# A change to a kernel

A Trainium2 kernel in raw Bass. Each change is traced through the code before it is run; then its result is given, and at the end why.

## The inputs

From the reference program:

~~~python
D_MODEL = 1024
BATCH = 1
SEQ = 512
DEPTH = 2
N_MIXERS = 3
N_A = len(range(0, DEPTH, N_MIXERS))
N_B = len(range(1, DEPTH, N_MIXERS))
N_C = len(range(2, DEPTH, N_MIXERS))
N_SUBLAYERS = 3
N_MOD = 3
CONV_WIDTH = 31
N_HEADS = 16
HEAD_DIM = D_MODEL // N_HEADS
Q_BLOCK = 128
POOL_WINDOWS = (2, 4, 8, 16)
POOL_GROUPS = len(POOL_WINDOWS)
POOL_GROUP_DIM = D_MODEL // POOL_GROUPS
D_FF = ((8 * D_MODEL // 3 + 127) // 128) * 128
EPS = 1e-6
kernel_name = "hybrid_conv_stickbreak_pool_macaron"
_drawn_inputs = setup_inputs
def setup_inputs(seed: int = 0) -> dict:
    key = jax.random.key(seed)
    ks = jax.random.split(key, 26)
    n = lambda k, shape, s: jax.random.normal(k, shape, jnp.float32) * s
    D, F, G = D_MODEL, D_FF, POOL_GROUP_DIM
    return {
        "x": n(ks[0], (BATCH, SEQ, D), 1.0),
        "c": n(ks[1], (BATCH, D), 1.0),
        "cond_w": n(ks[2], (D, D), D ** -0.5),
        "cond_b": n(ks[3], (D,), 0.02),
        "ada_w": n(ks[4], (DEPTH, D, N_SUBLAYERS * N_MOD * D), 0.1 * D ** -0.5),
        "ada_b": n(ks[5], (DEPTH, N_SUBLAYERS * N_MOD * D), 0.02),
        "norm_g": 1.0 + n(ks[6], (DEPTH, N_SUBLAYERS, D), 0.02),
        "ffn_w1": n(ks[7], (DEPTH, 2, D, F), D ** -0.5),
        "ffn_w3": n(ks[8], (DEPTH, 2, D, F), D ** -0.5),
        "ffn_w2": n(ks[9], (DEPTH, 2, F, D), F ** -0.5),
        "a_w_in": n(ks[10], (N_A, D, 2 * D), D ** -0.5),
        "a_b_in": n(ks[11], (N_A, 2 * D), 0.02),
        "a_dw": n(ks[12], (N_A, CONV_WIDTH, D), CONV_WIDTH ** -0.5),
        "a_dw_b": n(ks[13], (N_A, D), 0.02),
        "a_ln_g": 1.0 + n(ks[14], (N_A, D), 0.02),
        "a_ln_b": n(ks[15], (N_A, D), 0.02),
        "a_w_out": n(ks[16], (N_A, D, D), D ** -0.5),
        "a_b_out": n(ks[17], (N_A, D), 0.02),
        "b_w_qkv": n(ks[18], (N_B, D, 3 * D), D ** -0.5),
        "b_q_g": 1.0 + n(ks[19], (N_B, HEAD_DIM), 0.02),
        "b_k_g": 1.0 + n(ks[20], (N_B, HEAD_DIM), 0.02),
        "b_w_o": n(ks[21], (N_B, D, D), D ** -0.5),
        "p_w": n(ks[22], (N_C, POOL_GROUPS, G, G), G ** -0.5),
        "p_b": n(ks[23], (N_C, POOL_GROUPS, G), 0.02),
        "p_scale": 1.0 + n(ks[24], (N_C, D), 0.1),
    }
def setup_inputs(seed=0):
    import zlib
    import numpy as np
    out = dict(_drawn_inputs(seed))
    spreads = {}
    factors = {'cond_b': 8.0,
     'a_b_in': 4.394,
     'a_ln_g': 4.194,
     'a_ln_b': 4.71,
     'a_b_out': 2.816,
     'b_q_g': 8.0,
     'b_k_g': 22.63}
    for name, (base, spread) in spreads.items():
        noise = np.random.default_rng([zlib.crc32(name.encode()), seed]).standard_normal(out[name].shape)
        drawn = base * np.exp(spread * noise) if base else spread * noise
        out[name] = __import__('jax').numpy.asarray(drawn.astype(out[name].dtype))
    for name, factor in factors.items():
        out[name] = (out[name] * factor).astype(out[name].dtype)
    return out
~~~

## The kernel

This version passes the check below. Parts that the changes do not touch are left out, as marked.

~~~python
from contextlib import ExitStack
import numpy as np
import concourse.bass as bass
# ... lines 4 to 9 stand in the diff
S = 512
D = 1024
F = 2816
KD = D // P
KF = F // P
HF = KF // 2
W = 31
TP = [8] * 6 + [11, 16]
TG = [9] * 6 + [6, 3]
TV = [31 - p - g for p, g in zip(TP, TG)]
NPROD = 8
HEADS = 16
HD = D // HEADS
# ... lines 23 to 28 stand in the diff
NFFN = 4
PIECE = [slice(512, 1280), slice(0, 512)]
QL = S + (S - P) + P + (S - 2 * P)
N_UP = [0, 50, 88, 142]
# ... lines 33 to 40 left out
for _name, _n in (("norm_g", 6 * KD), ("ada_b", 2 * 9 * KD), ("cond_b", KD), ("c", KD), ("b_in", 2 * KD),
                  ("dw_b", KD), ("ln_g", KD), ("ln_b", KD), ("b_out", KD), ("qk_g", 2)):
# ... lines 43 to 51 left out
def trunk(nc, x_in, up_in, down_in, mix_in, ada_in, vec_in, dw_in, con_in, ind_in, sel_in, out):
    ctx = ExitStack()
    with ctx:
        def sb(name, shape, dt=F32):
            return ctx.enter_context(nc.sbuf_tensor(name, shape, dt))
        def sem(name):
            return ctx.enter_context(nc.semaphore(name))
        x = sb("x", [P, KD, S])
        h_hi = sb("h_hi", [P, KD, S], F32R)
        h_lo = sb("h_lo", [P, KD, S], F32R)
        act_tmp = sb("act_tmp", [P, 2, S])
        with nc.sbuf_tensor("sq_tmp", [P, 2, S], F32) as sq_tmp:
            pass
        parts = sb("parts", [P, 2, S], F32R)
        ss = sb("ss", [P, S])
# ... lines 67 to 75 left out
        e_pre = sb("e_pre", [P, KD])
        e_col = sb("e_col", [P, KD])
        gs = sb("gs", [P, KD])
        gb = sb("gb", [P, KD])
# ... lines 80 to 85 stand in the diff
        wsp = [w0, None]
        with ExitStack() as scope:
            def ov(name, shape, dt=F32):
                return scope.enter_context(nc.sbuf_tensor(name, shape, dt))
# ... lines 90 to 92 left out
            g_hi = ov("g_hi", [P, KF, S], F32R)
            g_lo = ov("g_lo", [P, KF, S], F32R)
# ... lines 95 to 97 left out
        with ExitStack() as scope:
            ov("pad_b", [P, 4 * SLAB])
            v = ov("v", [P, KD, S])
            u = ov("u", [P, 2, S + W - 1])
            u_hi = ov("u_hi", [P, 2, S + W - 1], F32R)
            u_lo = ov("u_lo", [P, 2, S + W - 1], F32R)
            v_odd = ov("v_odd", [P, S])
            v_pool = ov("v_pool", [P, 2, S])
            v_sum = ov("v_sum", [P, S])
            prod = ov("prod", [P, NPROD, S])
# ... lines 108 to 110 left out
            dw_lo = ov("dw_lo", [P, KD, W])
        with ExitStack() as scope:
            qk_s = ov("qk_s", [P, 2, 4, S], F32R)
            sp_hi = ov("sp_hi", [P, QL], F32R)
# ... lines 115 to 126 stand in the diff
            sel = ov("sel", [32, KD, P], F32R)
            y = ov("y", [32, 4, S])
            y_hi = ov("y_hi", [32, S], F32R)
            y_lo = ov("y_lo", [32, S], F32R)
# ... lines 131 to 133 left out
        ps = ctx.enter_context(nc.psum_tensor("ps", [P, 8, S], F32))
        pair = [[ps[:, 0, :], ps[:, 1, :]], [ps[:, 2, :], ps[:, 3, :]]]
        down_ps = [ps[:, 4, :], ps[:, 5, :]]
        row = ps[:, 6, :]
        ada_ps = ps[:, 7, 0:8]
        mean_row = ps[:, 7, :]
        zps = ps[:, :, :].rearrange("p b s -> p (b s)")
# ... lines 141 to 150 left out
        lo_done = sem("lo_done")
        slab_done = sem("slab_done")
# ... lines 153 to 205 left out
        ind_done = sem("ind_done")
        yv_done = sem("yv_done")
        ysq_done = sem("ysq_done")
        yn_step = sem("yn_step")
# ... lines 210 to 228 stand in the diff
        block = ctx.enter_context(nc.Block())
        def vcol(name, i, n=1):
            return vec[:, VEC[name] + i:VEC[name] + i + n]
        def mod(layer, sub, which, i=0, n=KD):
            at = ((layer * 3 + sub) * 3 + which) * KD + i
            return mods[:, at:at + n]
        def f32(ap):
            return ap.bitcast(F32)
        def z_of(t, p):
            base = 3 * S * (t % 2)
            return zps[:, base + PIECE[p].start:base + PIECE[p].stop]
        def spread_bank(b):
            return down_ps[b % 2] if b < KD or b >= 14 else ps[:, 6 + b % 2, :]
# ... lines 242 to 252 left out
        def _(sp):
            def load(n, src, cols=SLAB):
                if n >= 2:
                    sp.wait_ge(lo_done, n - 1)
                sp.dma_start(raw[n % 2][:, 0:cols], src).then_inc(raw_s[n % 2], 16)
# ... lines 258 to 323 left out
            sp.wait_ge(cum_done, 2 * HEADS)
# ... lines 325 to 334 left out
        def _(pool):
# ... lines 336 to 350 left out
            def acc_lows(j, n):
                with pool.Fori(0, n) as i:
                    pool.wait_ge(acch_done, i + (N_SPLIT[j] + 1))
                    pool.tensor_tensor(acc_lo, ada_acc[:, :], f32(acc_hi), ALU.subtract).then_inc(accl_done, 1)
# ... lines 355 to 368 left out
            def tap_matrices(c):
                if c >= 2:
                    pool.wait_ge(tapp_done, c - 1)
                for part, weight in ((0, f32(dw_hi[:, c, W - TP[c]:])), (1, dw_lo[:, c, W - TP[c]:])):
                    pool.tensor_tensor(
# ... lines 374 to 376 left out
                        ALU.mult).then_inc(tapw_done, 1)
# ... lines 378 to 398 left out
                pool.tensor_tensor(ss[:, :], a, prod[:, c, :], ALU.add).then_inc(ss_step, 1)
            for m in range(3, 6):
                for c in range(KD):
                    squares(m, c)
# ... lines 403 to 424 stand in the diff
        @block.scalar
        def _(act):
            def hi(n, cols=SLAB):
                act.wait_ge(raw_s[n % 2], 16 * (n // 2 + 1))
                if n >= 2:
                    act.wait_ge(slab_done, n - 1)
                act.activation(wsp[n % 2][:, 0, 0:cols], raw[n % 2][:, 0:cols], ACT.Copy).then_inc(hi_done, 1)
# ... lines 432 to 439 left out
            def table():
                act.wait_ge(ones_done, 2)
                act.activation(st[:, 20:21], ones[:, 0:1], ACT.Sqrt)
            def root(m):
                act.wait_ge(stat_done, m + 1)
                act.activation(st[:, 4:8], row[:, 0:4], ACT.Sqrt, bias=eps_col, scale=1.0 / D) \
                    .then_inc(sqrt_done, 1)
            def h_his(m, layer, sub):
                for c in range(KD):
                    act.wait_ge(t_done, KD * m + c + 1)
                    shift = mod(layer, sub, 0, c, 1)
                    if c % 2:
                        act.activation(t_buf(c), t_buf(c), ACT.Identity, bias=shift).then_inc(hsum_done, 1)
                        act.wait_ge(hsum_done, h_odd_parts(m) + c // 2 + 1)
                        act.activation(h_hi[:, c, :], t_buf(c), ACT.Copy).then_inc(hhi_done, 1)
                    else:
                        act.activation(h_hi[:, c, :], t_buf(c), ACT.Identity, bias=shift).then_inc(hhi_done, 1)
            def up_step(j, i, s, split=True, ada=False):
                n = N_UP[j] + 2 * i + s
                if ada and s == 0:
                    act.wait_ge(ada_step, 8 * (Q_FFN[j] + i) + (STEP0 - 48))
                    act.activation(acc_hi, ada_acc[:, :], ACT.Copy).then_inc(acch_done, 1)
                act.wait_ge(slab_done, n + 1)
                act.activation(act_tmp[:, s, :], pair[s][0], ACT.Silu).then_inc(silu_done, 1)
                act.wait_ge(g_full, KF * j + 2 * i + s + 1)
                act.activation(g_hi[:, 2 * i + s, :], act_tmp[:, s, :], ACT.Copy).then_inc(ghi_done, 1)
                if split:
                    act.wait_ge(raw_s[s], 16 * (N_UP[j] // 2 + 2) + 16 * i)
                    act.activation(wsp[s][:, 0, :], raw[s][:, :], ACT.Copy).then_inc(hi_done, 1)
# ... lines 469 to 509 left out
            for c in range(KD):
                act.wait_ge(slab_done, N_CONV + c + 1)
# ... lines 512 to 514 left out
                act.activation(u_hi[:, c % 2, W - 1:], u[:, c % 2, W - 1:], ACT.Copy).then_inc(uhi_done, 1)
# ... lines 516 to 532 left out
            for c in range(KD):
                act.wait_ge(t_done, KD * 2 + c + 1)
                act.activation(t_buf(c), t_buf(c), ACT.Silu, scale=vcol("ln_g", c),
                               bias=vcol("ln_b", c)).then_inc(yact_done, 1)
                act.wait_ge(yact_done, c + 1)
                act.activation(h_hi[:, c, :], t_buf(c), ACT.Copy).then_inc(hhi_done, 1)
# ... lines 539 to 560 left out
            for s in range(12):
                if s < 11:
                    hi(N_QKV + s + 2)
                if s < 8:
                    for c in (2 * s, 2 * s + 1):
                        act.wait_ge(qk_done, c + 1)
                        if c >= 2:
                            act.wait_ge(ind_done, c - 1)
                        act.activation(sq_tmp[:, c % 2, :], qk[:, c, :], ACT.Square).then_inc(qksq_done, 1)
# ... lines 570 to 593 stand in the diff
                if t == 0:
# ... lines 595 to 616 stand in the diff
            h_his(6, 1, 2)
            ffn(3, None, None, last=True)
        @block.vector
        def _(dve):
            def lo(n, cols=SLAB):
                dve.wait_ge(hi_done, n + 1)
                dve.tensor_tensor(wsp[n % 2][:, 1, 0:cols], raw[n % 2][:, 0:cols], f32(wsp[n % 2][:, 0, 0:cols]), ALU.subtract) \
                    .then_inc(lo_done, 1)
            def ada_half(q, s, buf, acc, rows=4):
                for k in range(rows):
                    a = (sum(START_ROWS[:q]) if isinstance(q, int) and q < 6 else 8 * q + (STEP0 - 48)) + 4 * s + k
                    col = 4 * s + k
                    w = e_col[:, col:col + 1] if not isinstance(q, int) or q >= 2 else vcol("c", col)
                    if s == 0 and k == 0:
                        dve.tensor_scalar(acc, buf[:, k, :], w, None, ALU.mult).then_inc(ada_step, 1)
                    else:
                        dve.wait_ge(ada_step, a)
                        dve.scalar_tensor_tensor(out=acc, in0=buf[:, k, :], scalar=w, in1=acc, op0=ALU.mult,
# ... lines 635 to 643 left out
            def factor(m):
                vv, sd, y0, y1 = st[:, 0:4], st[:, 4:8], st[:, 8:12], st[:, 16:20]
                dve.wait_ge(sqrt_done, m + 1)
                dve.tensor_scalar(vv, row[:, 0:4], 1.0 / D, EPS, ALU.mult, ALU.add).then_inc(vec_step, 1)
                dve.reciprocal(y0, sd).then_inc(vec_step, 1)
                dve.wait_ge(vec_step, 4 * m + 2)
                dve.tensor_tensor(y1, y0, y0, ALU.mult).then_inc(vec_step, 1)
# ... lines 651 to 658 left out
                for part in range(2):
                    if part == 1:
                        dve.tensor_tensor(y0, sd, f32(st_r[:, :]), ALU.subtract).then_inc(facr_step, 1)
                    dve.wait_ge(facr_step, 2 * m + part + 1)
                    dve.tensor_tensor(
# ... lines 664 to 666 left out
                        ALU.mult).then_inc(rdiag_done, 1)
            def h_lows(m, layer, sub):
                dve.wait_ge(mod_done, 2 + 18 * layer + 6 * sub + 4)
                dve.scalar_tensor_tensor(out=gs[:, :], in0=mod(layer, sub, 1), scalar=1.0,
                                         in1=vcol("norm_g", (3 * layer + sub) * KD, KD), op0=ALU.add,
                                         op1=ALU.mult).then_inc(gs_done, 1)
# ... lines 673 to 676 left out
                for c in range(0, KD, 2):
                    for b in (c, c + 1):
# ... lines 679 to 682 left out
                        dve.scalar_tensor_tensor(out=t_buf(b), in0=x[:, b, :], scalar=gs[:, b:b + 1],
                                                 in1=row, op0=ALU.mult, op1=ALU.mult).then_inc(t_done, 1)
# ... lines 685 to 688 left out
            def gate(layer, sub, k, factor_):
                dve.wait_ge(mod_done, 2 + 18 * layer + 6 * sub + 6)
                dve.tensor_scalar(gt[:, :], mod(layer, sub, 2), 1.0, factor_, ALU.add, ALU.mult).then_inc(gate_done, 1)
                dve.wait_ge(gate_done, k)
            def x_add(d, src):
                dve.scalar_tensor_tensor(out=x[:, d, :], in0=src, scalar=gt[:, d:d + 1], in1=x[:, d, :],
                                         op0=ALU.mult, op1=ALU.add).then_inc(x_done, 1)
            def up_step(j, i, s, ada, split=True, take=True):
# ... lines 697 to 699 left out
                dve.tensor_tensor(act_tmp[:, s, :], act_tmp[:, s, :], pair[s][1], ALU.mult).then_inc(g_full, 1)
                dve.wait_ge(ghi_done, f + 1)
                dve.tensor_tensor(g_lo[:, 2 * i + s, :], act_tmp[:, s, :], f32(g_hi[:, 2 * i + s, :]),
                                  ALU.subtract).then_inc(g_done, 1)
# ... lines 704 to 774 left out
            dve.tensor_tensor(dw_lo[:, :, :], dw[:, :, :], f32(dw_hi[:, :, :]), ALU.subtract).then_inc(dws_done, 1)
            for b in range(2):
                dve.memset(u[:, b, 0:W - 1], 0.0)
                dve.memset(f32(u_hi[:, b, 0:W - 1]), 0.0)
                last = dve.memset(f32(u_lo[:, b, 0:W - 1]), 0.0)
                last.then_inc(pad_done, 1)
# ... lines 781 to 805 left out
            for c in range(KD):
                dve.wait_ge(sig_done, c + 1)
                dve.scalar_tensor_tensor(out=u[:, c % 2, W - 1:], in0=pair[c % 2][0], scalar=vcol("b_in", c),
                                         in1=act_tmp[:, c % 2, :], op0=ALU.add, op1=ALU.mult).then_inc(u_done, 1)
                dve.wait_ge(uhi_done, c + 1)
                dve.tensor_tensor(u_lo[:, c % 2, W - 1:], u[:, c % 2, W - 1:], f32(u_hi[:, c % 2, W - 1:]),
                                  ALU.subtract).then_inc(ulo_done, 1)
# ... lines 813 to 839 left out
            for c in range(KD + 1):
                if c < KD:
                    if c >= 4:
                        dve.wait_ge(h_done, h_parts(2) + c - 3)
                    dve.tensor_tensor(t_buf(c), v[:, c, :], row, ALU.mult).then_inc(t_done, 1)
# ... lines 845 to 850 left out
            dve.tensor_tensor(gb[:, :], gt[:, :], vcol("b_out", 0, KD), ALU.mult).then_inc(gb_done, 1)
# ... lines 852 to 855 left out
            for i in range(4):
# ... lines 857 to 860 left out
                for b in range(2):
                    if b == 0 and i >= 1:
                        dve.wait_ge(half_done, i)
                    else:
                        dve.wait_ge(slab_done, N_OUT + i + 1)
                    x_add(2 * i + b, pair[i % 2][b])
# ... lines 867 to 869 left out
            h_lows(4, 1, 0)
            lo(N_UP[2] + 1)
            ffn(2, 4, 1, 0, N_QKV)
# ... lines 873 to 878 stand in the diff
                dve.wait_ge(ind_done, KD * (g + 1))
                dve.tensor_scalar(y[:, 0, :], ps[0:32, 6 + g, :], 1.0 / HD, EPS, ALU.mult, ALU.add).then_inc(yv_done, 1)
                dve.wait_ge(ysq_done, g + 1)
                dve.reciprocal(y[:, 2, :], y[:, 1, :]).then_inc(yn_step, 1)
                dve.wait_ge(yn_step, 4 * g + 1)
                dve.tensor_tensor(y[:, 3, :], y[:, 2, :], y[:, 2, :], ALU.mult).then_inc(yn_step, 1)
                dve.wait_ge(yn_step, 4 * g + 2)
                dve.scalar_tensor_tensor(out=y[:, 3, :], in0=y[:, 3, :], scalar=-0.5, in1=y[:, 0, :], op0=ALU.mult,
                                         op1=ALU.mult).then_inc(yn_step, 1)
                dve.wait_ge(yn_step, 4 * g + 3)
                dve.scalar_tensor_tensor(out=y[:, 3, :], in0=y[:, 3, :], scalar=1.5, in1=y[:, 2, :], op0=ALU.add,
                                         op1=ALU.mult).then_inc(yn_step, 1)
                dve.wait_ge(yn_step, 4 * g + 4)
                if g == 1:
                    dve.wait_ge(bc_done, KD)
                dve.tensor_copy(y_hi[:, :], y[:, 3, :]).then_inc(y_done, 1)
                dve.wait_ge(y_done, 2 * g + 1)
# ... lines 896 to 915 stand in the diff
                    head_factors(0)
                if s == 8:
                    head_factors(1)
# ... lines 919 to 921 left out
            def split_qk(c):
                b = c % 2
                if c >= 2:
# ... lines 925 to 978 stand in the diff
                    lo(N_WO + i + 2)
                elif i == 2:
                    lo(N_UP[3])
                for b in range(2):
                    if b == 0 and i >= 1:
                        dve.wait_ge(half_done, 3 + i)
                    else:
                        dve.wait_ge(slab_done, N_WO + i + 1)
                    x_add(2 * i + b, pair[i % 2][b])
            h_lows(6, 1, 2)
            lo(N_UP[3] + 1)
            ffn(3, 6, 1, 2, None, last=True)
        @block.tensor
        def _(pe):
            def triple(dst, a_hi_, a_lo_, b_hi_, b_lo_, start, stop):
                pe.matmul(dst, a_hi_, b_hi_, start=start, stop=False, skip_group_check=True)
                pe.matmul(dst, a_hi_, b_lo_, start=False, stop=False, skip_group_check=True)
                return pe.matmul(dst, a_lo_, b_hi_, start=False, stop=stop, skip_group_check=True)
            def two_chunks(slot, banks, m=None, between=None):
                w = wsp[slot]
                for k in range(KD):
                    if k == 2 and between:
                        between()
                    at = [slice((2 * k + b) * P, (2 * k + b + 1) * P) for b in range(2)]
                    if m is None:
                        for b in range(2):
                            last = triple(banks[b], w[:, 0, at[b]], w[:, 1, at[b]], h_hi[:, k, :], h_lo[:, k, :],
# ... lines 1006 to 1016 left out
                    for b in range(2):
                        last = pe.matmul(banks[b], w[:, 0, at[b]], h_lo[:, k, :], start=False, stop=(k == KD - 1),
                                         skip_group_check=True)
                return last
            def two_chunks_in_turn(slot, banks):
                w = wsp[slot]
                for b in range(2):
                    for k in range(KD):
                        at = slice((2 * k + b) * P, (2 * k + b + 1) * P)
                        last = triple(banks[b], w[:, 0, at], w[:, 1, at], h_hi[:, k, :], h_lo[:, k, :],
                                      k == 0, k == KD - 1)
                    last.then_inc((half_done, slab_done)[b], 1)
# ... lines 1029 to 1031 left out
            def sums(m):
                def add(src, first, sem_):
                    for c in range(4):
                        last = pe.matmul(row[:, c:c + 1], src[:, c * P:(c + 1) * P], ones[:, 0:1],
                                         start=(first and c == 0), stop=(not first or m == 2), skip_group_check=True)
                    if sem_ is not None:
                        last.then_inc(sem_, 1)
# ... lines 1039 to 1051 left out
            def ada_reduce(q, acc):
                pe.wait_ge(ada_step, 8 * q + (STEP0 - 40))
                for c in range(4):
                    last = pe.matmul(ada_ps[:, 2 * c:2 * c + 1], acc[:, c * P:(c + 1) * P], ones[:, 0:1], start=True, stop=True)
                last.then_inc(ada_sum, 1)
            def ada_reduce_split(n):
                pe.wait_ge(accl_done, n)
                for c in range(4):
                    at = slice(c * P, (c + 1) * P)
                    pe.matmul(ada_ps[:, 2 * c:2 * c + 2], acc_hi[:, at], ones_r[:, 0:2], start=True, stop=False)
                    last = pe.matmul(ada_ps[:, 2 * c:2 * c + 2], acc_lo[:, at], ones_r[:, 0:2], start=False, stop=True)
                last.then_inc(ada_sum, 1)
            def start_group(q, between=None):
# ... lines 1065 to 1070 left out
                for c in range(4):
                    for k in range(START_ROWS[q] - 4, 4):
                        b = e_col[:, 4 + k:5 + k] if q >= 2 else vcol("c", 4 + k)
                        last = pe.matmul(ada_ps[:, 2 * c:2 * c + 1], w[:, k, c * P:(c + 1) * P], b,
                                         start=(c == 0 and k == START_ROWS[q] - 4), stop=False, skip_group_check=True)
                last.then_inc(start_pe, 1)
# ... lines 1077 to 1079 left out
                for c in range(4):
                    last = pe.matmul(ada_ps[:, 2 * c:2 * c + 1], act_tmp[:, q % 2, c * P:(c + 1) * P], ones[:, 0:1],
                                     start=False, stop=True, skip_group_check=True)
                last.then_inc(ada_sum, 1)
            def up_step(j, i, s, m, ada):
                pe.wait_ge(lo_done, N_UP[j] + 2 * i + s + 1)
                reduce_ = (lambda: ada_reduce_split(N_SPLIT[j] + i)) if ada and s == 1 else None
                two_chunks(s, pair[s], m, reduce_).then_inc(slab_done, 1)
            def ffn(j, m):
# ... lines 1089 to 1099 left out
                with pe.Fori(0, KD // 2) as i:
                    for s in range(2):
                        for half in range(2):
                            pe.wait_ge(lo_done, N_DOWN[j] + 4 * i + 2 * s + half + 1)
                            pe.wait_ge(g_done, KF * j + HF * (half + 1))
                            w = wsp[half]
                            for k in range(HF):
                                at = slice(k * P, (k + 1) * P)
                                f = HF * half + k
                                last = triple(down_ps[s], w[:, 0, at], w[:, 1, at], g_hi[:, f, :], g_lo[:, f, :],
                                              f == 0, f == KF - 1)
                            last.then_inc(slab_done, 1)
# ... lines 1112 to 1124 left out
            def conv_in(c):
# ... lines 1126 to 1128 left out
                two_chunks(c % 2, pair[c % 2], 1 if c == 0 else None).then_inc(slab_done, 1)
            def conv_taps(c):
# ... lines 1131 to 1135 left out
                for t in range(TP[c]):
                    at = slice(t * P, (t + 1) * P)
                    u0 = W - TP[c] + t
                    last = triple(down_ps[c % 2], w[:, 0, at], w[:, 1, at], u_hi[:, c % 2, u0:u0 + S],
                                  u_lo[:, c % 2, u0:u0 + S], t == 0, t == TP[c] - 1)
                last.then_inc(tapp_done, 1)
# ... lines 1142 to 1151 left out
            for i in range(4):
# ... lines 1153 to 1155 left out
                if i == 0:
                    two_chunks(0, pair[0], 2).then_inc(slab_done, 1)
                else:
                    two_chunks_in_turn(i % 2, pair[i % 2])
# ... lines 1160 to 1164 left out
            def head_sums(c):
                pe.wait_ge(con_s, 48)
                pe.wait_ge(qksq_done, c + 1)
                pe.matmul(ps[0:32, 6 + c // KD, :], ind[:, c % KD, :], sq_tmp[:, c % 2, :], start=(c % KD == 0),
# ... lines 1169 to 1175 left out
                pe.matmul(spread_bank(b), w, y_lo[:, :], start=False, stop=True).then_inc(bc_done, 1)
            for s in range(12):
                n = N_QKV + s
                pe.wait_ge(lo_done, n + 1)
# ... lines 1180 to 1185 stand in the diff
                        for k in range(KD):
                            at = slice(2 * P * k, 2 * P * (k + 1))
                            cols = slice(P * c, P * (c + 1))
                            last = triple(dst, h_hi[:, k, cols], h_lo[:, k, cols], w[:, 0, at], w[:, 1, at],
                                          k == 0, k == KD - 1)
                    last.then_inc(slab_done, 1)
                if 1 <= s <= 8:
                    head_sums(2 * s - 2)
                    head_sums(2 * s - 1)
                if s >= 5:
                    for b in range(2 * (s - 5), 2 * (s - 5) + 2):
                        head_spread(b)
# ... lines 1198 to 1267 stand in the diff
                                  k == 0, k == KD - 1)
            last.then_inc(slab_done, 1)
            for i in range(1, 4):
                pe.wait_ge(lo_done, N_WO + i + 1)
                if i >= 2:
                    pe.wait_ge(x_done, 4 * KD + 2 * (i - 1))
                two_chunks_in_turn(i % 2, pair[i % 2])
            stats(6)
            ffn(3, 6)
def kernel(**inputs):
# ... lines 1278 to 1280 left out
    def cols(v):
        return np.ascontiguousarray(v.reshape(-1, P).T)
    def slabs(w, rows, width):
        w = w.reshape(-1, w.shape[-2] // (rows * P), rows, P, w.shape[-1] // width, width)
        return w.transpose(0, 4, 1, 3, 2, 5).reshape(-1, P, rows * width)
    up = np.stack([a["ffn_w1"].reshape(NFFN, KD, P, KF, P), a["ffn_w3"].reshape(NFFN, KD, P, KF, P)], axis=4)
    up = up.transpose(0, 3, 2, 1, 4, 5).reshape(NFFN * KF, P, SLAB)
    down = slabs(a["ffn_w2"].reshape(NFFN, F, D), HF, P)
# ... lines 1289 to 1300 left out
    con = np.stack([np.eye(P), np.where(i[:, None] >= i[None, :], NEG, 0.0),
# ... lines 1302 to 1320 left out
~~~

## The check

Each version is built for the chip and then run in the instruction-level simulator with its race detector on. The run must end, and the outputs must be finite and agree with the reference within bounds. A version can fail by a data race, a semaphore race, a deadlock, NaN or inf, wrong values, a read of memory that it has not written, or a refusal by the build. The simulator fills memory that was never written with NaN and refuses most reads of bytes that still belong to an earlier tile.

## Change 1, to the kernel above

~~~diff
--- before.py
+++ after.py
@@ -4,6 +4,7 @@
 from concourse import mybir
 F32 = mybir.dt.float32
 F32R = mybir.dt.float32r
+U32 = mybir.dt.uint32
 ALU = mybir.AluOpType
 ACT = mybir.ActivationFunctionType
 P = 128
@@ -23,6 +24,7 @@
 EPS = 1e-6
 EXP_LN_SET = 6
 NEG = -1.0e30
+SIGNLESS = 0x7FFFFFFF
 SLAB = KD * 2 * P
 DOWN = HF * P
 GW = 512
@@ -80,6 +82,7 @@
         gt = sb("gt", [P, KD])
         st = sb("st", [P, 24])
         eps_col = st[:, 22:23]
+        q_gain = st[:, 23:24]
         raw0 = sb("raw0", [P, SLAB])
         w0 = sb("w0", [P, 2, SLAB], F32R)
         raw = [raw0, None]
@@ -115,12 +118,9 @@
             ov("pad_c", [P, 3 * SLAB - 2 * 4 * S - QL])
             sp_abs = ov("sp_abs", [P, 2, QL])
             sp_lo = ov("sp_lo", [P, QL], F32R)
-            a_hi = ov("a_hi", [P, QL], F32R)
-            a_lo = ov("a_lo", [P, QL], F32R)
-            a_f = ov("a_f", [P, QL])
+            a_f = ov("a_f", [P, 4, QL])
             qk = ov("qk", [P, 2 * KD, S])
-            v_hi = ov("v_hi", [P, 4, D], F32R)
-            v_lo = ov("v_lo", [P, 4, D], F32R)
+            v_f = ov("v_f", [P, 4, D])
             con = ov("con", [P, 4, P], F32R)
         with ExitStack() as scope:
             ov("pad_d", [P, 3 * SLAB])
@@ -210,19 +210,18 @@
         y_done = sem("y_done")
         bc_done = sem("bc_done")
         qkn_done = sem("qkn_done")
-        vhi_done = sem("vhi_done")
-        vlo_done = sem("vlo_done")
-        qks_step = sem("qks_step")
+        vf_done = sem("vf_done")
+        qg_done = sem("qg_done")
+        qkhi_done = sem("qkhi_done")
+        qklo_done = sem("qklo_done")
         z_done = sem("z_done")
         ln_step = sem("ln_step")
         sp_done = sem("sp_done")
         sphi_done = sem("sphi_done")
-        splo_b_done = sem("splo_b_done")
-        splo_a_done = sem("splo_a_done")
+        abs_done = sem("abs_done")
+        splo_done = sem("splo_done")
         cum_done = sem("cum_done")
         a_done = sem("a_done")
-        ahi_done = sem("ahi_done")
-        alo_done = sem("alo_done")
         av_done = sem("av_done")
         ohi_done = sem("ohi_done")
         o_done = sem("o_done")
@@ -403,22 +402,16 @@
                 h_odds(m)
                 if m < 5:
                     acc_lows(m - 2, min(Q_BODIES[m - 2], 10))
-            def sp_low(t):
-                pool.wait_ge(sphi_done, 2 * t + 1)
-                if t >= 1:
-                    pool.wait_ge(cum_done, 2 * t)
-                pool.tensor_tensor(sp_lo[:, PIECE[0]], sp_abs[:, t % 2, PIECE[0]], f32(sp_hi[:, PIECE[0]]),
-                                   ALU.subtract).then_inc(splo_b_done, 1)
-            def a_low(t):
-                pool.wait_ge(ahi_done, t + 1)
-                if t >= 1:
-                    pool.wait_ge(av_done, t)
-                pool.tensor_tensor(a_lo[:, :], a_f[:, :], f32(a_hi[:, :]), ALU.subtract).then_inc(alo_done, 1)
-            for t in range(HEADS):
-                sp_low(t)
-                if t >= 1:
-                    a_low(t - 1)
-            a_low(HEADS - 1)
+            def split_low(c):
+                b = c % 2
+                pool.wait_ge(qkhi_done, 2 * c + 1)
+                pool.tensor_tensor(qk_s[:, b, 1, :], qk[:, c, :], f32(qk_s[:, b, 0, :]), ALU.subtract) \
+                    .then_inc(qklo_done, 1)
+                pool.wait_ge(qkhi_done, 2 * c + 2)
+                pool.tensor_tensor(qk_s[:, b, 3, :], qk[:, KD + c, :], f32(qk_s[:, b, 2, :]), ALU.subtract) \
+                    .then_inc(qklo_done, 1)
+            for c in range(KD):
+                split_low(c)
             for c in range(KD):
                 squares(6, c)
             h_odds(6)
@@ -570,24 +563,21 @@
                 else:
                     act.wait_ge(slab_done, N_QKV + s + 1)
                     for b in range(2):
-                        act.activation(v_hi[:, 2 * b:2 * b + 2, 256 * (s - 8):256 * (s - 7)],
+                        act.activation(v_f[:, 2 * b:2 * b + 2, 256 * (s - 8):256 * (s - 7)],
                                        pair[s % 2][b].rearrange("p (c n) -> p c n", c=2), ACT.Copy) \
-                            .then_inc(vhi_done, 1)
+                            .then_inc(vf_done, 1)
                 if s == 4:
                     y_root(0)
                 if s == 8:
                     y_root(1)
-            def o_high(t):
-                act.wait_ge(av_done, t + 1)
-                q = slice(HD * (t % 2), HD * (t % 2) + HD)
-                act.activation(h_hi[q, t // 2, :], ps[q, 6 + t % 2, :], ACT.Copy).then_inc(ohi_done, 1)
-            def weights(t):
-                for p in range(2):
-                    act.wait_ge(cum_done, 2 * t + p + 1)
-                    if t >= 1 and p == 0:
-                        act.wait_ge(ahi_done, t)
-                        act.wait_ge(alo_done, t)
-                    act.activation(a_f[:, PIECE[p]], z_of(t, p), ACT.Exp).then_inc(a_done, 1)
+            def o_high(c):
+                act.wait_ge(av_done, c + 1)
+                act.activation(h_hi[:, c, :], ps[:, 6 + c % 2, :], ACT.Copy).then_inc(ohi_done, 1)
+            def weights(t, p):
+                act.wait_ge(cum_done, 2 * t + p + 1)
+                if t >= 4 and p == 0:
+                    act.wait_ge(av_done, t // 2 - 1)
+                act.activation(a_f[:, t % 4, PIECE[p]], z_of(t, p), ACT.Exp).then_inc(a_done, 1)
             act.add_instruction(mybir.InstLoadActFuncSet(
                 name=nc.get_next_instruction_name(), engine=mybir.EngineType.Activation, act_func_set_id=EXP_LN_SET))
             for t in range(HEADS):
@@ -595,22 +585,25 @@
                     act.wait_ge(bc_done, 2 * KD)
                 for p in range(2):
                     w = sp_abs[:, t % 2, PIECE[p]]
-                    act.wait_ge(z_done, 2 * t + p + 1)
-                    if t >= 2:
-                        act.wait_ge((splo_b_done, splo_a_done)[p], t - 1)
-                    act.activation(w, z_of(t, p), ACT.Abs).then_inc(ln_step, 1)
-                    act.wait_ge(ln_step, 6 * t + 3 * p + 1)
+                    if p == 0:
+                        act.wait_ge(z_done, 2 * t + 1)
+                        if t >= 2:
+                            act.wait_ge(splo_done, 2 * (t - 2) + 1)
+                        act.activation(w, z_of(t, 0), ACT.Abs).then_inc(ln_step, 1)
+                        act.wait_ge(ln_step, 5 * t + 1)
+                    else:
+                        act.wait_ge(abs_done, t + 1)
                     act.activation(w, w, ACT.Exp, scale=-1.0).then_inc(ln_step, 1)
-                    act.wait_ge(ln_step, 6 * t + 3 * p + 2)
+                    act.wait_ge(ln_step, 5 * t + 2 * p + 2)
                     act.activation(w, w, ACT.Ln, bias=ones[:, 0:1]).then_inc(ln_step, 1)
-                if t >= 1:
-                    weights(t - 1)
-                if t >= 2:
-                    o_high(t - 2)
-            weights(HEADS - 1)
-            o_high(HEADS - 2)
+                    if t >= 1:
+                        weights(t - 1, p)
+                if t % 2 and t >= 3:
+                    o_high((t - 3) // 2)
+            for p in range(2):
+                weights(HEADS - 1, p)
             hi(N_WO + 1)
-            o_high(HEADS - 1)
+            o_high(KD - 1)
             table()
             out_steps(N_WO, 6, N_UP[3])
             root(6)
@@ -873,6 +866,8 @@
             h_lows(5, 1, 1)
             lo(N_QKV + 1)
             dve.wait_ge(con_s, 48)
+            dve.tensor_scalar(q_gain, vcol("qk_g", 0), HD ** -0.5, None, ALU.mult).then_inc(qg_done, 1)
+            dve.wait_ge(qg_done, 1)
             dve.tensor_copy(con[:, :, :], con_f[:, :, :]).then_inc(conr_done, 1)
             dve.tensor_copy(sel[:, :, :], sel_f[:, :, :]).then_inc(conr_done, 1)
             def head_factors(g):
@@ -896,20 +891,14 @@
                 dve.tensor_tensor(y_lo[:, :], y[:, 3, :], f32(y_hi[:, :]), ALU.subtract).then_inc(y_done, 1)
             def normalise(b):
                 dve.wait_ge(bc_done, b + 1)
-                dve.scalar_tensor_tensor(out=qk[:, b, :], in0=qk[:, b, :], scalar=vcol("qk_g", b // KD),
+                dve.scalar_tensor_tensor(out=qk[:, b, :], in0=qk[:, b, :], scalar=vcol("qk_g", 1) if b >= KD else q_gain,
                                          in1=spread_bank(b), op0=ALU.mult, op1=ALU.mult).then_inc(qkn_done, 1)
             for s in range(12):
                 n = N_QKV + s
-                dve.wait_ge(slab_done, n + 1)
                 if s < 8:
+                    dve.wait_ge(slab_done, n + 1)
                     for b in range(2):
                         dve.tensor_copy(qk[:, 2 * s + b, :], pair[s % 2][b]).then_inc(qk_done, 1)
-                else:
-                    for b in range(2):
-                        dve.wait_ge(vhi_done, 2 * (s - 8) + b + 1)
-                        at = (slice(None), slice(2 * b, 2 * b + 2), slice(256 * (s - 8), 256 * (s - 7)))
-                        dve.tensor_tensor(v_lo[at], pair[s % 2][b].rearrange("p (c n) -> p c n", c=2),
-                                          f32(v_hi[at]), ALU.subtract).then_inc(vlo_done, 1)
                 if s < 11:
                     lo(n + 2)
                 if s == 4:
@@ -925,54 +914,40 @@
                     dve.wait_ge(z_done, 4 * c - 4)
                 if c <= 1:
                     dve.wait_ge(qkn_done, (KD + 1, 2 * KD)[c])
-                dve.tensor_scalar(qk_s[:, b, 0, :], qk[:, c, :], HD ** -0.5, None, ALU.mult).then_inc(qks_step, 1)
-                dve.tensor_copy(qk_s[:, b, 2, :], qk[:, KD + c, :]).then_inc(qks_step, 1)
-                dve.wait_ge(qks_step, 4 * c + 1)
-                dve.scalar_tensor_tensor(out=qk_s[:, b, 1, :], in0=qk[:, c, :], scalar=HD ** -0.5,
-                                         in1=f32(qk_s[:, b, 0, :]), op0=ALU.mult, op1=ALU.subtract) \
-                    .then_inc(qks_step, 1)
-                dve.wait_ge(qks_step, 4 * c + 2)
-                dve.tensor_tensor(qk_s[:, b, 3, :], qk[:, KD + c, :], f32(qk_s[:, b, 2, :]), ALU.subtract) \
-                    .then_inc(qks_step, 1)
+                dve.tensor_copy(qk_s[:, b, 0, :], qk[:, c, :]).then_inc(qkhi_done, 1)
+                dve.tensor_copy(qk_s[:, b, 2, :], qk[:, KD + c, :]).then_inc(qkhi_done, 1)
+            def magnitude(t):
+                dve.wait_ge(z_done, 2 * t + 2)
+                dve.tensor_scalar(sp_abs[:, t % 2, PIECE[1]].bitcast(U32), z_of(t, 1).bitcast(U32), SIGNLESS, None,
+                                  ALU.bitwise_and).then_inc(abs_done, 1)
             def softplus(t, p):
                 w = sp_abs[:, t % 2, PIECE[p]]
-                dve.wait_ge(ln_step, 6 * t + 3 * p + 3)
+                dve.wait_ge(ln_step, 5 * t + 2 * p + 3)
                 dve.scalar_tensor_tensor(out=w, in0=z_of(t, p), scalar=0.0, in1=w, op0=ALU.max, op1=ALU.add) \
                     .then_inc(sp_done, 1)
                 dve.wait_ge(sp_done, 2 * t + p + 1)
                 if t >= 1:
                     dve.wait_ge(cum_done, 2 * t)
                 dve.tensor_copy(sp_hi[:, PIECE[p]], w).then_inc(sphi_done, 1)
-                if p == 1:
-                    dve.wait_ge(sphi_done, 2 * t + 2)
-                    dve.tensor_tensor(sp_lo[:, PIECE[1]], w, f32(sp_hi[:, PIECE[1]]), ALU.subtract) \
-                        .then_inc(splo_a_done, 1)
-            def a_high(t):
-                dve.wait_ge(a_done, 2 * t + 2)
-                if t >= 1:
-                    dve.wait_ge(av_done, t)
-                dve.tensor_copy(a_hi[:, :], a_f[:, :]).then_inc(ahi_done, 1)
-            def o_low(t):
-                q = slice(HD * (t % 2), HD * (t % 2) + HD)
-                dve.wait_ge(ohi_done, t + 1)
-                dve.tensor_tensor(h_lo[q, t // 2, :], ps[q, 6 + t % 2, :], f32(h_hi[q, t // 2, :]), ALU.subtract) \
+                dve.wait_ge(sphi_done, 2 * t + p + 1)
+                dve.tensor_tensor(sp_lo[:, PIECE[p]], w, f32(sp_hi[:, PIECE[p]]), ALU.subtract).then_inc(splo_done, 1)
+            def o_low(c):
+                dve.wait_ge(ohi_done, c + 1)
+                dve.tensor_tensor(h_lo[:, c, :], ps[:, 6 + c % 2, :], f32(h_hi[:, c, :]), ALU.subtract) \
                     .then_inc(o_done, 1)
             split_qk(0)
             normalise(14)
             normalise(15)
             for t in range(HEADS):
+                magnitude(t)
                 softplus(t, 0)
                 softplus(t, 1)
-                if t >= 1:
-                    a_high(t - 1)
-                if t >= 2:
-                    o_low(t - 2)
                 if t % 2 == 0 and t // 2 + 1 < KD:
                     split_qk(t // 2 + 1)
-            a_high(HEADS - 1)
-            o_low(HEADS - 2)
+                if t % 2 and t >= 3:
+                    o_low((t - 3) // 2)
             lo(N_WO + 1)
-            o_low(HEADS - 1)
+            o_low(KD - 1)
             gate(1, 1, 5, 1.0)
             for i in range(4):
                 if i < 2:
@@ -1180,6 +1155,8 @@
                 if s < 8:
                     two_chunks(s % 2, pair[s % 2], 5 if s == 0 else None).then_inc(slab_done, 1)
                 else:
+                    if s >= 10:
+                        pe.wait_ge(vf_done, 2 * (s - 9))
                     w = wsp[s % 2]
                     for c in range(4):
                         dst = pair[s % 2][c // 2][:, 256 * (c % 2):256 * (c % 2) + 256]
@@ -1198,70 +1175,69 @@
             at_key = [0, S, 2 * S, 2 * S - P]
             def span(base, c, q0):
                 return slice(base + at_key[c] + q0 - P * c, base + at_key[c] + S - P * c)
-            def logits(t):
+            def logits(t, p):
                 base = 3 * S * (t % 2)
+                blocks = ((1, 3, 2), (0,))[p]
                 c2, half = t // 2, t % 2
                 rows = slice(HD * half, HD * half + HD)
-                pe.wait_ge(qks_step, 4 * c2 + 4)
+                pe.wait_ge(qklo_done, 2 * c2 + 2)
                 if t == 1:
                     pe.wait_ge(qkn_done, 2 * KD)
                 if t == 0:
                     pe.wait_ge(conr_done, 2)
-                    pe.wait_ge(vlo_done, 8)
-                for p, blocks in enumerate(((1, 3, 2), (0,))):
-                    if t >= 2:
-                        pe.wait_ge(a_done, 2 * (t - 2) + p + 1)
+                    pe.wait_ge(vf_done, 8)
+                if t >= 2:
+                    pe.wait_ge(a_done, 2 * (t - 2) + p + 1)
+                for c in blocks:
+                    pe.matmul(zps[:, base + at_key[c]:base + at_key[c] + P], con[:, 0, :], con[:, 1, :],
+                              start=(c != 3), stop=False, skip_group_check=True)
+                for c in blocks:
+                    keys = slice(P * c, P * (c + 1))
+                    seen = slice(P * c, S)
+                    last = triple(zps[:, span(base, c, P * c)], qk_s[rows, c2 % 2, 2, keys],
+                                  qk_s[rows, c2 % 2, 3, keys], qk_s[rows, c2 % 2, 0, seen],
+                                  qk_s[rows, c2 % 2, 1, seen], False, False)
+                last.then_inc(z_done, 1)
+            def suffix(t, p):
+                base = 3 * S * (t % 2)
+                blocks = ((1, 2, 3), (0,))[p]
+                for part in (sp_hi, sp_lo):
+                    pe.wait_ge(sphi_done if part is sp_hi else splo_done, 2 * t + p + 1)
                     for c in blocks:
-                        pe.matmul(zps[:, base + at_key[c]:base + at_key[c] + P], con[:, 0, :], con[:, 1, :],
-                                  start=(c != 3), stop=False, skip_group_check=True)
-                    for c in blocks:
-                        keys = slice(P * c, P * (c + 1))
-                        seen = slice(P * c, S)
-                        last = triple(zps[:, span(base, c, P * c)], qk_s[rows, c2 % 2, 2, keys],
-                                      qk_s[rows, c2 % 2, 3, keys], qk_s[rows, c2 % 2, 0, seen],
-                                      qk_s[rows, c2 % 2, 1, seen], False, False)
-                    last.then_inc(z_done, 1)
-            def suffix(t):
-                base = 3 * S * (t % 2)
-                for p, blocks in enumerate(((1, 2, 3), (0,))):
-                    for part in (sp_hi, sp_lo):
-                        if part is sp_hi:
-                            pe.wait_ge(sphi_done, 2 * t + p + 1)
-                        else:
-                            pe.wait_ge((splo_b_done, splo_a_done)[p], t + 1)
-                        for c in blocks:
-                            for later in range(c, 4):
-                                last = pe.matmul(zps[:, span(base, c, P * later)],
-                                                 con[:, 2 if later == c else 3, :],
-                                                 part[:, span(0, later, P * later)],
-                                                 start=False, stop=(part is sp_lo), skip_group_check=True)
-                    last.then_inc(cum_done, 1)
-            def values(t):
-                c2 = t // 2
-                cols = slice(P * c2, P * (c2 + 1))
-                pe.wait_ge(ahi_done, t + 1)
-                pe.wait_ge(alo_done, t + 1)
-                if t >= 2:
-                    pe.wait_ge(o_done, t - 1)
+                        for later in range(c, 4):
+                            last = pe.matmul(zps[:, span(base, c, P * later)],
+                                             con[:, 2 if later == c else 3, :],
+                                             part[:, span(0, later, P * later)],
+                                             start=False, stop=(part is sp_lo), skip_group_check=True)
+                last.then_inc(cum_done, 1)
+            def values(c2):
+                pe.wait_ge(a_done, 4 * c2 + 4)
+                if c2 >= 2:
+                    pe.wait_ge(o_done, c2 - 1)
                 for c in range(4):
-                    last = triple(ps[:, 6 + t % 2, P * c:S], v_hi[:, c, cols], v_lo[:, c, cols],
-                                  a_hi[:, span(0, c, P * c)], a_lo[:, span(0, c, P * c)], c == 0, c == 3)
+                    for half in range(2):
+                        cols = slice(P * c2 + HD * half, P * c2 + HD * (half + 1))
+                        last = pe.matmul(ps[HD * half:HD * half + HD, 6 + c2 % 2, P * c:S], v_f[:, c, cols],
+                                         a_f[:, (2 * c2 + half) % 4, span(0, c, P * c)], start=(c == 0), stop=(c == 3),
+                                         skip_group_check=True)
                 last.then_inc(av_done, 1)
             head_spread(14)
             head_spread(15)
-            logits(0)
+            for p in range(2):
+                logits(0, p)
             for t in range(HEADS):
-                if t + 1 < HEADS:
-                    logits(t + 1)
-                suffix(t)
-                if t >= 1:
-                    values(t - 1)
+                for p in range(2):
+                    if t + 1 < HEADS:
+                        logits(t + 1, p)
+                    suffix(t, p)
+                if t % 2 == 0 and t >= 2:
+                    values(t // 2 - 1)
             pe.wait_ge(lo_done, N_WO + 1)
             pe.wait_ge(a_done, 2 * (HEADS - 1))
             for k in range(KD):
                 if k == KD - 1:
-                    values(HEADS - 1)
-                pe.wait_ge(o_done, 2 * k + 2)
+                    values(KD - 1)
+                pe.wait_ge(o_done, k + 1)
                 for b in range(2):
                     at = slice((2 * k + b) * P, (2 * k + b + 1) * P)
                     last = triple(pair[0][b], wsp[0][:, 0, at], wsp[0][:, 1, at], h_hi[:, k, :], h_lo[:, k, :],
~~~

### Trace

1. Hunks in order.
 - Constants `U32` and `SIGNLESS`; `q_gain = st[:, 23:24]`.
 - Overlay: `a_hi`/`a_lo` go and `a_f` gets 4 slots; `v_hi`/`v_lo` become F32 `v_f`; `qk`, `v_f` and `con` move.
 - Semaphores: new `vf_done`, `qg_done`, `qkhi_done`, `qklo_done`, `abs_done`, `splo_done`; the split and low-part ones go.
 - Pool: `sp_low`/`a_low` are replaced by `split_low`, writing `qk_s[:, b, 1/3]`.
 - ACT: `v_f` copies, `o_high` per pair of heads, `weights(t, p)`, one Abs per head, 5 `ln_step` per head.
 - DVE: `q_gain`; no `slab_done` wait for s>=8; `split_qk` does highs only; `magnitude`; both `sp_lo` pieces; `o_low` per pair.
 - PE: `vf_done` wait at s>=10; `logits`/`suffix` per piece; `values(c2)` in F32 with 64-row outputs in banks 6/7.

2. Space, in words per partition. QL = 512+384+128+256 = 1280. `qk_s` 4096 + `sp_hi` 1280 + pad 768 = 6144. The part before `qk` goes from 7680 to 8960, so `qk` is 15104..23295, `v_f` 23296..27391 and `con` 27392..27903. The scope ends 2816 words earlier than before.

3. Does moved `con` land on live `g_lo`? The offset of `g_lo` depends on left-out lines, but such an overlap is likely. `con` is written after `h_lows(5,1,1)`, which needs the finished x of `ffn(2)` and so all its down matmuls. The later g writes of `ffn(3)` follow the output projection, after every read of `con` and `v_f`. No conflict either way.

4. Scope d (`sel`, `y`, `y_hi`, `y_lo`) starts at 6144, over `sp_abs` and maybe `a_f`. Could `magnitude(0)` overwrite `y_lo` under a spread? DVE runs `normalise(15)` first, which waits `bc_done` 16. ACT still waits `bc_done` 2*KD at t=0. Closed.

5. Removed wait: DVE at s=11 no longer waits for slab 11, and `qk_s` overlays the second weight slab area. `split_qk(0)` follows the s loop. Only b=14 and 15 are normalised outside it, so 12 and 13 are inside. `head_spread(13)` is issued after slab 11, and the Trainium skill's tensor page states that matmuls complete in program order. `normalise(13)` waiting `bc_done` 14 therefore covers slab 11. `lo(n+2)` is covered through `hi`, which waits `slab_done` n+1.

6. V banks. Slab s=8 writes banks 0,1; its `lo_done` comes after DVE's copies of s=6. s=9 likewise follows s=7. s=10 waits `vf_done` 2 (both s=8 copies), s=11 waits 4, and `logits(0)` waits 8. ACT's copies at s=8 need only slab 8 and `hi`, and `y_root(1)` behind them goes back to head sums that PE issues by trip 8, so no cycle forms.

7. q/k split. `split_qk(0)` increments `qkhi_done` to 1, 2; Pool waits 1, 2 and gives `qklo_done` 2; `logits(0)` waits 2. Reuse for c=2: `z_done` 4 means heads 0 and 1, the users of c=0, are through. For c=7: 24 means heads up to 11. Pool's writes inherit this via `qkhi_done`; its reads of the old highs precede `qklo_done`, which gated those logits. Scale 1/8 is now in `q_gain`, an exact power of two, ordered by `qg_done` 1. Printed uses of `st` stop at column 22 apart from this one.

8. `ln_step`: head t does Abs 5t+1, Exp 5t+2, Ln 5t+3, then Exp 5t+4, Ln 5t+5. ACT waits 5t+1, 5t+2 and 5t+4; DVE waits 5t+3 and 5t+5. All match for t=0, 7, 15.

9. `magnitude(t)` reads bank 0 or 3 after `z_done` 2t+2. ACT meanwhile reads banks 1,2 (or 4,5) or the other parity. `suffix(t,0)` writes only blocks 1..3; `suffix(t,1)` waits `sphi_done` 2t+2, after the DVE read. Its output slot's last readers at t-2 are covered: softplus(t-1) waited `cum_done` 2t-2, which follows both `splo_done` of t-2. Is the AND legal? Both sides are 4-byte, and the skill's page on DVE scalars says bit-vector immediates are raw 32-bit patterns. How the builder encodes the Python integer is unprinted; this remains the main doubt.

10. `sp_hi`/`sp_lo` reuse: softplus waits `cum_done` 2t, both suffixes of t-1. `sp_lo` reads `sp_hi` after `sphi_done` 2t+p+1. ACT's Abs on slot t%2 waits `splo_done` 2(t-2)+1, the piece-0 low of t-2. Suffix piece 0 reads only blocks 1..3; piece 1 reads everything, with both done.

11. PE cycle. At trip t: `logits(t+1,0)` needs `a_done` 2t-1, i.e. weights(t-1,0), which needs `cum_done` 2t-1 from the prior trip. `suffix(t,0)` needs DVE past `magnitude(t)`, `z_done` 2t+2, from the prior trip. `logits(t+1,1)` needs `a_done` 2t, i.e. ACT through Exp/Ln(t,1), needing only `abs_done` t+1 and `cum_done` 2t. No dependence on `suffix(t,1)`. At t=3, `logits(4)` needs `qklo_done` 6, which Pool gives after DVE's t=2 end; the PE counts that DVE needs by then, `z_done` 6 and `cum_done` 4, come from PE's trip t=1. It runs on.

12. `a_f` slots: head u=4 waits `av_done` 1 (heads 0,1); u=5 waits 1; u=15 waits 6 (heads 10,11). `values(c2)` waits `a_done` 4c2+4, issued at t=2c2+2, when ACT reaches weights(2c2+1). `values(6)` comes at t=14: `a_done` 28, fine.

13. `values` matmuls: F32 with F32, K=128, M=64, outputs at partition 0 or 64, both legal column-tile starts. Each half's first has `start`; the PSUM page gives zero regions per quadrant, so half 1 does not clear half 0. c=0 covers all 512 columns. Bank 6/7 reuse: c2=2 waits `o_done` 1, c2=7 waits 6. The spreads' readers of these banks are done by `qkn_done` 16 at t=1.

14. Tail. ACT and DVE handle c=6 at t=15 ((15-3)//2=6), then c=7 after weights(15) and the WO slab. PE waits `a_done` 30 before banks 0,1; k=6 waits `o_done` 7; `values(7)` waits 32 before k=7 needs 8. `cum_done` reaches 32, so the WO load on SP proceeds. Pool's `squares(6, c)` needs updated x, later than all `qk` reads. No missing increment.

15. No fault found. The riskiest new access is DVE's early `split_qk(0)` into the weight overlay, closed by `dve.wait_ge(bc_done, b + 1)` in `normalise(13)`. The residual risk is the integer mask on a bitcast PSUM operand. The forecast is a pass.

Verdict before the run: it passes the check (chance of passing: 83 in 100).

### Result

The version passed the check. It also gave the right result on a Trainium2 chip.

## Why change 1 passed

A near version failed with a data race:

~~~text
PsumBankConflict: PSUM bank conflict (core 0): PE WRITE(ps) and the earlier Activation READ(ps) both use PSUM bank 2, partitions 0-31, and nothing orders them: the earlier instruction is Activation instruction #535 and engine PE is only synchronized with Activation instructions through #534.
Prior Instruction I-1998 : ACT Activation wait:S[slab_done]>=136 out=[dt.float32@v_f_set+256:[[4096, 128], [1024, 2], [1, 256]]] in=[dt.float32@ps_set+1024:[[4096, 128], [1, 512]], 0, 1, 0] func=ActivationFunctionType.Copy  update:S[vf_done]++1
[cut]
~~~

From that version to this one:

~~~diff
--- before.py
+++ after.py
@@ -1156,4 +1156,6 @@
                     two_chunks(s % 2, pair[s % 2], 5 if s == 0 else None).then_inc(slab_done, 1)
                 else:
+                    if s >= 10:
+                        pe.wait_ge(vf_done, 2 * (s - 9))
                     w = wsp[s % 2]
                     for c in range(4):
~~~

Slabs 8 to 11 write their V products into `pair[s % 2]`, so slab 11 reuses banks 2 and 3 while ACT may still be copying slab 9 out of them. The old DVE `v_lo` step waited `vhi_done` before `lo(n + 2)`, so `lo_done` told PE that both copies had finished. The change removes that step.

What remains is too early. ACT issues `hi(N_QKV + s + 2)` before the copies of trip s, and `lo_done` of slab 11 follows only that `hi`.

The near version shows the gap. Its ACT read starts at `ps` word 1024, bank 2, and writes `v_f` from word 256, so s=9 and b=0. PE is ordered through #534, likely that `hi`, but not through #535, the copy. The PE write is likely slab 11.

The added `pe.wait_ge(vf_done, 2 * (s - 9))` asks for 4 at s=11: both copies of s=8 and both of s=9. At s=10 it asks for 2. There another chain likely helps, since `y_root(1)` follows the s=8 copies and `head_spread(8)` needs its result; those wait lines are partly left out.

The deciding rule, in the message and on the PSUM skill page, is that two engines on one bank and quadrant must be ordered.

The trace in hindsight. The forecast was right. Step 6 decided it: it gave the waits 2 and 4 and tied them to the copies, though it did not say why `lo_done` alone falls short. Step 4 is false in "Could `magnitude(0)` overwrite `y_lo`": that write covers overlay words 6144 to 6655, inside `sel` (6144 to 7167), while `y_lo` is at 9728 to 10239; the `bc_done` 16 wait protects `sel` as well. Steps 3 and 5 rested on left-out lines for the place of `g_lo`, the second weight slab and the calls of `normalise(12)` and `normalise(13)`. The doubt of step 9 is settled: the build took the `SIGNLESS` mask on the bitcast PSUM operand, and the result was right in the simulator and on the chip.

To carry over. When a change removes one engine's pass over a PSUM bank, check whether the writer's remaining wait covers the other engine's last read of that bank, or only an instruction queued before that read.
